# A change to a kernel

A Trainium2 kernel in raw Bass. Each change is traced through the code before it is run; then its result is given, and at the end why.

## The inputs

From the reference program:

~~~python
D_MODEL = 1024
BATCH = 1
SEQ = 1024
DEPTH = 1
DEC_BATCH = 8
DEC_SEQ = 4
PAST_LEN = 8192
PAGE_SIZE = 128
D_MIX = 2 * D_MODEL
D_SSM = D_MIX // 2
SSM_HEAD_DIM = 64
SSM_HEADS = D_SSM // SSM_HEAD_DIM
SSM_GROUPS = 2
HEADS_PER_GROUP = SSM_HEADS // SSM_GROUPS
SSM_STATE = 128
CONV_K = 4
C_CONV = D_SSM + 2 * SSM_GROUPS * SSM_STATE
SSD_CHUNK = 128
D_SG = D_MIX - D_SSM
SG_CHUNK = 128
SG_HEADS = 8
SG_HEAD_DIM = D_SG // SG_HEADS
IN_COLS = D_SSM + C_CONV + SSM_HEADS + 2 * D_SG
N_EXPERT_GROUPS = 4
EXPERTS_PER_GROUP = 8
N_EXPERTS = N_EXPERT_GROUPS * EXPERTS_PER_GROUP
TOP_K = 2
D_FF_EXPERT = D_MODEL // 2
MOE_BLOCK = 128
EPS = 1e-6
kernel_name = 'hymba_ssd_gmlp_hiermoe_step'
~~~

The reference program's inputs, by name, type and shape:

~~~text
x_prompt: float32 [1, 1024, 1024]
x_sample: float32 [8, 4, 1024]
state_conv: float32 [1, 8, 3, 1536]
state_ssm: float32 [1, 8, 2, 8, 64, 128]
norm_mix_w: float32 [1, 1024]
w_in: float32 [1, 1024, 4624]
conv_w: float32 [1, 4, 1536]
conv_b: float32 [1, 1536]
dt_bias: float32 [1, 16]
a_log: float32 [1, 16]
d_skip: float32 [1, 16]
ssm_norm_w: float32 [1, 1024]
sg_norm_w: float32 [1, 1024]
sg_w: float32 [1, 8, 128, 128]
sg_b: float32 [1, 8, 128]
w_out: float32 [1, 2048, 1024]
norm_ffn_w: float32 [1, 1024]
w_router_group: float32 [1, 1024, 4]
b_router_group: float32 [1, 4]
w_router_expert: float32 [1, 1024, 32]
b_router_expert: float32 [1, 32]
w_gate: float32 [1, 32, 1024, 512]
w_up: float32 [1, 32, 1024, 512]
w_down: float32 [1, 32, 512, 1024]
norm_final_w: float32 [1024]
~~~

## The kernel

This version passes the check below. Parts that the changes do not touch are left out, as marked.

~~~python
import math
from contextlib import ExitStack
import concourse.bass as bass
from concourse import mybir
ALU = mybir.AluOpType
ACT = mybir.ActivationFunctionType
AX = mybir.AxisListType
F32 = mybir.dt.float32
I32 = mybir.dt.int32
U32 = mybir.dt.uint32
F32R = mybir.dt.float32r
P = 128
D = 1024
KT = D // P
SEQ = 1024
DEC_B, DEC_S = 8, 4
TS = DEC_B * DEC_S
T = SEQ + TS
NT = SEQ // P
HEADS, HD, NSTATE, GROUPS = 16, 64, 128, 2
CONV_K = 4
C_CONV = D + 2 * GROUPS * NSTATE
SGH = 8
E, EG, EPG = 32, 4, 8
FF = D // 2
EPS = 1e-6
MAXBLK = -(-2 * T // P) + E
# ... lines 28 to 32 left out
CT_N = 12
N_TILES = 36
Q_Z, Q_V = 12, 20
def wait(eng, sem, value):
    if not (isinstance(value, int) and value <= 0):
        eng.wait_ge(sem, value)
def then_own(eng, ins, sem, value):
    ins.then_inc(sem, 1)
    eng.wait_ge(sem, value)
def rows_of(t):
    return TS if isinstance(t, int) and t == NT else P
def split_product(nc, acc, parts_l, parts_r, start, stop):
    (lh, ll), (rh, rl) = parts_l, parts_r
    nc.tensor.matmul(acc, lh, rh, start=start, stop=False)
    nc.tensor.matmul(acc, lh, rl, start=False, stop=False)
    return nc.tensor.matmul(acc, ll, rh, start=False, stop=stop)
# ... lines 49 to 53 left out
    def after(ins):
        done(ins)
        pool.wait_ge(C["const_made"], made[0])
    def select(t, pattern, base, mult, op=ALU.is_ge, fill=0.0):
        after(nc.gpsimd.affine_select(out=t, in_=t, compare_op=op, fill=fill, base=base, pattern=pattern,
                                      channel_multiplier=mult))
# ... lines 60 to 63 left out
    for name, step, mult, op in (("le", 1, -1, ALU.is_ge), ("lt", 1, -1, ALU.is_gt), ("gt", -1, 1, ALU.is_gt)):
# ... lines 65 to 88 left out
SMALL_AT = 152320
ARENA = 203904
TABLES_AT = 194560
PLACE_AT = SMALL_AT + 20480
GROUP = 3
def front(nc, A, S, C, bank):
    with ExitStack() as ctx:
        def sem(name):
            return ctx.enter_context(nc.semaphore(name))
        at = S["at"]
        used = [SMALL_AT]
        def own(name, shape, dt=F32):
            t = at(name, used[0], shape, dt)
            used[0] += -(-4 * math.prod(shape[1:]) // 32) * 32
            assert used[0] <= ARENA, (name, used[0])
            return t
# ... lines 105 to 145 left out
        tail = own("tail", [P, CT_N, DEC_B + 1, CONV_K - 1])
# ... lines 147 to 158 left out
        def late(name, shape):
            t = at(name, spare[0], shape)
            spare[0] += -(-4 * math.prod(shape[1:]) // 32) * 32
            assert spare[0] <= old_conv_at + 2464, name
            return t
# ... lines 164 to 168 left out
        run, dtk = S["run"], S["dtk"]
# ... lines 170 to 182 left out
        hn = [at("hn0", SMALL_AT, [P, D]), at("hn1", SMALL_AT + 7168, [P, D])]
        junk = at("junk", SMALL_AT + 11264, [P, D])
# ... lines 185 to 198 left out
        zeroed, consts_done = sem("zeroed"), sem("consts_done")
        out_stored = sem("front_out_stored")
# ... lines 201 to 205 left out
        yo_used, yd_used, gated, y_rms, yn_ready = (sem(n) for n in ("yo_used", "yd_used", "gated", "y_rms", "yn_ready"))
# ... lines 207 to 213 left out
        late_loaded = sem("late_loaded")
# ... lines 215 to 224 left out
        tail_stored, dve_own, act_own = sem("tail_stored"), sem("dve_own"), sem("act_own")
# ... lines 226 to 240 left out
        def rows(t):
            return slice(t * P, t * P + rows_of(t))
        block = ctx.enter_context(nc.Block())
        @block.sync
        def _(sp):
            def load_w(q):
                sp.dma_start(w[q % 2][:], A["w_in_tiles"][q]).then_inc(w_loaded[q % 2], 16)
            def load_x(t):
                src = xs if t == NT else xp[rows(t), :]
# ... lines 250 to 439 left out
        def _(pe):
# ... lines 441 to 473 left out
            def turn(q):
# ... lines 475 to 479 left out
                for g in range(3):
# ... lines 481 to 486 left out
                    for s in range(4 if g < 2 else 1):
                        t = 4 * g + s
                        r = rows_of(t)
                        dst = bank[3 + g][:, s * P:(s + 1) * P] if t < NT else bank[5][0:TS, 384:512]
                        last = nc.tensor.transpose(dst, feat[j][:, t * P:t * P + r], C["ident"][:])
# ... lines 492 to 506 left out
                last = nc.tensor.transpose(bank[6][0:r, 32 * t:32 * t + 32], dt_raw[:, rows(t)], C["ident"][0:32, 0:32])
# ... lines 508 to 514 left out
            for q in range(3, Q_V):
# ... lines 516 to 529 left out
                if q == Q_Z + 3:
                    pe.wait_ge(seg_ready, 1)
                    acc = bank[6][0:TS, :].rearrange("p (h l) -> p h l", h=HEADS)
# ... lines 533 to 564 left out
                        last = nc.tensor.transpose(banks[half][:, q * P:q * P + r], y_t[0:r, k * P:(k + 1) * P], C["ident"][0:r, 0:r])
                    last.then_inc(yT_psum, 1)
            for i in range(NT):
# ... lines 568 to 577 left out
                def sums(quarters):
                    for q in quarters:
                        if q >= 2:
                            pe.wait_ge(seg_exp, 4 * i + q)
                        acc = bank[6 + q % 2][:].rearrange("p (h l) -> p h l", h=4)
                        nc.tensor.matmul(acc, gt_r[:], seg_h[:, 4 * q:4 * q + 4, :], start=True, stop=False)
                        nc.tensor.matmul(acc, gt_r[:], seg_l[:, 4 * q:4 * q + 4, :], start=False, stop=True).then_inc(seg_psum, 1)
                def diag(hd):
# ... lines 586 to 668 left out
                        last = nc.tensor.transpose(banks[half][:, q * P:q * P + r], hn[t % 2][0:r, k * P:(k + 1) * P], C["ident"][0:r, 0:r])
# ... lines 670 to 676 left out
            def counts(g):
                pe.wait_ge(assigned, g + 1)
                acc = bank[7][:, 0:E * (GROUP + 1)].rearrange("p (t e) -> p t e", e=E)
# ... lines 680 to 743 left out
                                last = nc.tensor.transpose(bank[6 + c // 4][0:TS, (c % 4) * P:(c % 4 + 1) * P], yoT_s[:, c, :], C["ident"][:])
# ... lines 745 to 773 left out
        def _(act):
            links = [0]
            S["act_own"] = act_own, links
            def after(ins):
                links[0] += 1
                then_own(act, ins, act_own, links[0])
            def norm_stats(t):
# ... lines 781 to 784 left out
                nc.scalar.activation(stat[j][0:r, 1:2], stat[j][0:r, 0:1], ACT.Sqrt, bias=C["eps"][0:r, :],
                                     scale=1.0 / D).then_inc(rms_done, 1)
# ... lines 787 to 1018 left out
        def _(dve):
            for j in range(2):
                nc.vector.memset(raw[j][:, 0:3], 0.0).then_inc(zeroed, 1)
            links = [0]
# ... lines 1023 to 1026 left out
            def after(ins):
                linked(ins)
                dve.wait_ge(dve_own, links[0])
# ... lines 1030 to 1094 left out
            def dt_begin():
                dve.wait_ge(dt_psum, NB3 + 1)
                got = bank[6][:, 0:32 * (NT + 1)].rearrange("p (t c) -> p t c", c=32)
# ... lines 1098 to 1120 left out
                nc.vector.tensor_tensor(dta_s[:], dta_s[:], C["same"][:, 0:TS:DEC_S].unsqueeze(2).to_broadcast([TS, DEC_B, HEADS]),
                                        ALU.mult).then_inc(consts_done, 1)
# ... lines 1123 to 1196 left out
            for i in range(NT):
# ... lines 1198 to 1232 left out
                for g in range(GROUPS):
# ... lines 1234 to 1237 left out
                    ins = nc.vector.tensor_tensor(y[:, s], y[:, s], z[:, s], ALU.mult)
# ... lines 1239 to 1265 left out
            def finish_sg(t):
# ... lines 1267 to 1270 left out
                for q in range(2):
                    dve.wait_ge(sv_psum, 2 * t + q + 1)
                    hs = slice(4 * q, 4 * q + 4)
                    got = bank[6 + q][:].rearrange("p (h t) -> p h t", h=4)[:, :, 0:r]
                    if r == P:
                        ins = nc.vector.tensor_tensor(ysgt[:, hs, :], got, sgb[:, hs, :], ALU.add)
                    else:
                        for hh in range(4):
                            seqs = lambda s: s.rearrange("p (b s) -> p b s", s=DEC_S)
                            ins = nc.vector.tensor_tensor(seqs(ysgt[:, 4 * q + hh, 0:TS]), seqs(got[:, hh, :]),
# ... lines 1281 to 1327 left out
            def route(g):
                t0 = GROUP * g
                tiles = slice(t0, t0 + GROUP)
# ... lines 1331 to 1366 left out
            def gates(g):
                tiles = slice(GROUP * g, GROUP * (g + 1))
# ... lines 1369 to 1377 left out
                after(nc.vector.tensor_tensor(S["gate"][:, tiles, :], top, wide(r1[:, 3, :], 2), ALU.mult))
            def count(g):
                tiles = slice(GROUP * g, GROUP * (g + 1))
                dve.wait_ge(count_psum, g + 1)
                wait(dve, counted, g)
                got = bank[7][:, 0:E * (GROUP + 1)].rearrange("p (t e) -> p t e", e=E)
                after(nc.vector.tensor_tensor(S["before"][:, tiles, :], got[:, 0:GROUP, :], run[:].unsqueeze(1).to_broadcast([P, GROUP, E]), ALU.add))
                nc.vector.tensor_tensor(run[:], got[:, GROUP, :], run[:], ALU.add).then_inc(counted, 1)
            def place(g):
                tiles = slice(GROUP * g, GROUP * (g + 1))
                if g == 0:
                    dve.wait_ge(old_stored, 16 * DEC_B)
# ... lines 1390 to 1401 left out
                dve.wait_ge(dve_own, links[0])
# ... lines 1403 to 1421 left out
            for g in range(3):
                for k in range(16):
                    if g == 0:
                        if k == 0:
                            dve.wait_ge(late_loaded, 32)
# ... lines 1427 to 1464 left out
        def _(pool):
# ... lines 1466 to 1468 left out
            def store_turned(q, dst, col):
                j = 0 if q >= Q_V else q % 2
                pool.wait_ge(tr_free, 3 * turn_of(q) + 3)
                pool.dma_start(dst[0:SEQ, col:col + P].rearrange("(t p) c -> p t c", p=P), stage[j][:, 0:NT, :]).then_inc(stage_stored[j], 16)
                pool.dma_start(dst[SEQ:T, col:col + P], stage[j][0:TS, NT, :]).then_inc(stage_stored[j], 16)
            def segs(i):
                pool.wait_ge(seg_psum, 4 * i + 1)
                for seg, part in ((seg_h, dta_h), (seg_l, dta_l)):
                    ins = nc.gpsimd.tensor_tensor(seg[:], C["le"][:].unsqueeze(1).to_broadcast([P, HEADS, P]),
# ... lines 1478 to 1484 left out
            for q in range(Q_V - 1):
# ... lines 1486 to 1493 left out
                if q == Q_Z + 1:
                    pool.wait_ge(consts_done, N_CONSTS)
                    for seg, part in ((seg_hs, dta_h), (seg_ls, dta_l)):
                        ins = nc.gpsimd.tensor_tensor(seg[:], le_s[:].unsqueeze(1).to_broadcast([TS, HEADS, TS]),
# ... lines 1498 to 1512 left out
            for i in range(NT):
# ... lines 1514 to 1523 left out
                wait(pool, gated, i)
# ... lines 1525 to 1546 left out
def experts(nc, A, S, C, bank):
    with ExitStack() as ctx:
        def sb(name, shape, dt=F32):
            return ctx.enter_context(nc.sbuf_tensor(name, shape, dt))
        def sem(name):
            return ctx.enter_context(nc.semaphore(name))
        at = S["at"]
        used = [TABLES_AT]
        def own(name, shape, dt=F32):
            t = at(name, used[0], shape, dt)
            used[0] += -(-4 * math.prod(shape[1:]) // 32) * 32
            assert used[0] <= ARENA, (name, used[0])
            return t
        N_ASG = 2 * (NT + 1)
        over = own("over", [P, E, NT + 1])
        n_blk, blk_end, row0 = own("n_blk", [P, E]), own("blk_end", [P, E]), own("row0", [P, E])
# ... lines 1563 to 1573 stand in the diff
        wgu, wd, wgu_h = (S[n] for n in ("wgu", "wd", "wgu_h"))
        wgu_l = at("wgu_l", 104448, [P, KT, 2, FF], F32R)
# ... lines 1576 to 1584 stand in the diff
        src_ready, dst_ready, xg_loaded = sem("src_ready"), sem("dst_ready"), sem("xg_loaded")
        gu_split, gu_used = sem("gu_split"), sem("gu_used")
        down_high, down_split, down_used = sem("down_high"), sem("down_split"), sem("down_used")
        x_high, h_high = sem("xb_high"), sem("h_high")
        silu_done, hid_ready = sem("silu_done"), sem("hid_ready")
# ... lines 1590 to 1596 stand in the diff
            return eng.value_load(blk_i[0:1, MAXBLK:MAXBLK + 1], min_val=MINBLK - 3, max_val=MAXBLK - 3)
        @block.sync
        def _(sp):
            def expert(i):
                e = sp.value_load(blk_i[0:1, bass.ds(i, 1)], min_val=0, max_val=E - 1)
                return bass.ds(e, 1)
            def load_gate_up(i):
                e = expert(i)
                at = [held(sp, i * 4 + (p - 3)) for p in range(4)]
                for p in range(4):
                    wait(sp, gu_split, at[p])
                    sp.dma_start(wgu[:, 2 * p:2 * p + 2].rearrange("p k n f -> p (k n f)"), A["w_gate_up"][e, p].rearrange("e p f -> p (e f)")).then_inc(gate_up_loaded[p], 16)
            def load_down(i):
                e = expert(i)
                at = [held(sp, i * 4 + (p - 3)) for p in range(4)]
# ... lines 1612 to 1636 stand in the diff
                                    bounds_check=T - 1, oob_is_err=False).then_inc(xg_loaded, 16)
            m = blocks_but_three(pool)
            def gather(i):
                wait(pool, xg_loaded, i * 16)
                then_own(pool, nc.gpsimd.tensor_copy(src[:], of_row[:, 0, bass.ds(i, 1)]), src_ready, i)
                wait(pool, xT_psum, i * 2)
                pool.sem_inc(holder, 1)
                pool.indirect_dma_start(out=xg[:], out_offset=None, in_=S["hn"],
# ... lines 1645 to 1669 stand in the diff
                pe.wait_ge(xg_loaded, i * 16 + 16)
                wait(pe, xT_done, i)
                for half in range(2):
                    for q in range(4):
                        last = nc.tensor.transpose(bank[4 + half][:, q * P:(q + 1) * P], xg[:, (4 * half + q) * P:(4 * half + q + 1) * P],
                                                   C["ident"][:])
                    last.then_inc(xT_psum, 1)
            def gate_up(i):
                wait(pe, hid_ready, i)
                for k in range(KT):
                    if k % 2 == 0:
                        pe.wait_ge(gu_split, i * 4 + (k // 2 + 1))
# ... lines 1682 to 1686 left out
                    if k % 2:
                        last.then_inc(gu_used, 1)
            def turn_hid(i):
                pe.wait_ge(hid_ready, i + 1)
                for f in range(FF // P):
                    last = nc.tensor.transpose(bank[6][:, f * P:(f + 1) * P], hid[:, f * P:(f + 1) * P], C["ident"][:])
                last.then_inc(hT_psum, 1)
            def down(i, first=2, turn_hid_at=None):
                pe.wait_ge(hT_done, i + 1)
                parts = (hT_h, hT_l) if first == 2 else (last_h, last_l)
                wait(pe, y_done, i if first == 2 else 0)
                for f in range(FF // P):
                    if f == turn_hid_at:
                        turn_hid(i + 1)
                    pe.wait_ge(down_split, i * 4 + (f + 1))
# ... lines 1702 to 1704 left out
                                             start=(f == 0), stop=(f == FF // P - 1))
                    last.then_inc(down_used, 1)
            for a in range(N_ASG):
                if a % (2 * GROUP) == 0 and a < 4 * GROUP + 1:
                    pe.wait_ge(placed, 1 if a < 4 * GROUP else 2)
                r = P if a < 2 * NT else TS
# ... lines 1711 to 1717 stand in the diff
            gate_up(0)
            turn_x(1)
            turn_hid(0)
            with pe.Fori(1, m + 1) as i:
                gate_up(i)
                turn_x(i + 1)
                down(i - 1)
                turn_hid(i)
# ... lines 1726 to 1731 stand in the diff
                for p in pieces:
                    act.wait_ge(gate_up_loaded[p], i * 16 + 16)
                    wait(act, gu_used, i * 4 + (p - 3))
                    s = slice(2 * p, 2 * p + 2)
                    nc.scalar.copy(wgu_h[:, s], wgu[:, s]).then_inc(gu_high, 1)
            def high_down(i, pieces=range(4)):
                for p in pieces:
                    act.wait_ge(down_loaded[p], i * 16 + 16)
                    wait(act, down_used, i * 4 + (p - 3))
                    nc.scalar.copy(wd_h[:, p, :], wd[:, p, :]).then_inc(down_high, 1)
            def high_x(i):
                act.wait_ge(xT_psum, i * 2 + 2)
                wait(act, gu_used, i * 4)
                nc.scalar.copy(xh[:], S["banks45"][:].rearrange("p (k t) -> p k t", k=KT)).then_inc(x_high, 1)
            def silu(i):
                act.wait_ge(gu_used, i * 4 + 4)
                wait(act, hid_ready, i)
                nc.scalar.activation(act_g[:], bank[0][:, :], ACT.Silu).then_inc(silu_done, 1)
            def high_hid(i, part=hT_h):
                act.wait_ge(hT_psum, i + 1)
                wait(act, down_used, i * 4 if part is hT_h else 0)
                nc.scalar.copy(part[:], bank[6][:].rearrange("p (k t) -> p k t", k=4)).then_inc(h_high, 1)
            high_x(0)
            m = blocks_but_three(act) + 1
            def block_of(i):
                high_gate_up(i + 1, range(3))
                silu(i)
                high_x(i + 1)
                high_gate_up(i + 1, range(3, 4))
                high_down(i)
                high_hid(i)
            block_of(0)
            with act.Fori(1, m + 1) as i:
                block_of(i)
            silu(m + 1)
# ... lines 1767 to 1772 stand in the diff
            def after(ins):
                links[0] += 1
                then_own(dve, ins, chain, links[0])
            after(nc.vector.tensor_tensor(over[:], S["run"][:].unsqueeze(2).to_broadcast([P, E, NT + 1]),
                                          C["row_step"][:].unsqueeze(1).to_broadcast([P, E, NT + 1]), ALU.is_gt))
            after(nc.vector.tensor_reduce(n_blk[:], over[:], AX.X, ALU.add))
# ... lines 1779 to 1782 left out
            def blocks_of(a0, a1):
# ... lines 1784 to 1788 left out
                nc.vector.tensor_tensor(in_block[:, a0:a1, :], C["column_no"][:, 0:WIDE].unsqueeze(1).to_broadcast([P, n, WIDE]),
                                        of_block[:, a0:a1].unsqueeze(2).to_broadcast([P, n, WIDE]), ALU.is_equal).then_inc(placed, 1)
            def place_last():
# ... lines 1792 to 1796 left out
                tiles = slice(2 * GROUP, 3 * GROUP)
# ... lines 1798 to 1810 left out
            nc.vector.tensor_scalar(blk_i[:, MAXBLK:], blk_end[0:1, E - 1:E], -3.0, None, ALU.add).then_inc(table_ready, 1)
            after(nc.vector.tensor_scalar(ended[:], blk_end[0:MAXBLK, :], C["row_no"][0:MAXBLK, :], None, ALU.is_le))
            after(nc.vector.tensor_reduce(blk_col[:], ended[:], AX.X, ALU.add))
            nc.vector.tensor_scalar(blk_col[:], blk_col[:], float(E - 1), None, ALU.min).then_inc(blk_ready, 1)
            dve.wait_ge(rows_psum, 1)
            signed = of_row_f[:, 1, :]
            after(nc.vector.tensor_copy(signed, bank[0][:, 0:MAXBLK]))
            after(nc.vector.tensor_scalar(of_row_f[:, 2, :], signed, 0.0, float(4 * T), ALU.is_equal, ALU.mult))
            after(nc.vector.scalar_tensor_tensor(out=of_row_f[:, 0, :], in0=signed, scalar=-1.0, in1=signed, op0=ALU.mult, op1=ALU.max))
            after(nc.vector.scalar_tensor_tensor(out=of_row_f[:, 0, :], in0=of_row_f[:, 0, :], scalar=-1.0, in1=of_row_f[:, 2, :],
# ... lines 1821 to 1835 stand in the diff
                for p in pieces:
                    dve.wait_ge(gu_high, i * 4 + (p + 1))
                    s = slice(2 * p, 2 * p + 2)
                    nc.vector.tensor_tensor(wgu_l[:, s], wgu[:, s], wgu_h[:, s].bitcast(F32), ALU.subtract).then_inc(gu_split, 1)
            def low_x(i):
                dve.wait_ge(x_high, i + 1)
                nc.vector.tensor_tensor(xl[:], S["banks45"][:].rearrange("p (k t) -> p k t", k=KT), xh[:].bitcast(F32), ALU.subtract).then_inc(xT_done, 1)
            def low_down(i, pieces=range(4)):
                for p in pieces:
                    dve.wait_ge(down_high, i * 4 + (p + 1))
                    nc.vector.tensor_tensor(wd_l[:, p, :], wd[:, p, :], wd_h[:, p, :].bitcast(F32), ALU.subtract).then_inc(down_split, 1)
            def low_hid(i, parts=(hT_h, hT_l)):
                dve.wait_ge(h_high, i + 1)
                nc.vector.tensor_tensor(parts[1][:], bank[6][:].rearrange("p (k t) -> p k t", k=4), parts[0][:].bitcast(F32),
                                        ALU.subtract).then_inc(hT_done, 1)
# ... lines 1851 to 1854 left out
            def block_of(i, first=False):
                low_gate_up(i + 1, range(3))
                gated(i)
                low_x(i + 1)
                low_gate_up(i + 1, range(3, 4))
                low_down(i)
                if not first:
                    unload_y(i - 1)
                low_hid(i)
# ... lines 1864 to 1991 stand in the diff
        def sb(name, shape, dt=F32):
            return ctx.enter_context(nc.sbuf_tensor(name, shape, dt))
        C = {
            "ident": sb("ident", [P, P]), "eps": sb("eps", [P, 1]), "ones": sb("ones", [P, P]), "le": sb("le", [P, P]),
            "lt": sb("lt", [P, P]), "gt": sb("gt", [P, P]), "same": sb("same", [TS, TS]),
            "repeat": sb("repeat", [DEC_S, TS]),
            "expert_no": sb("expert_no", [P, E]), "row_step": sb("row_step", [P, NT + 1]),
            "row_no": sb("row_no", [P, 1]), "token_no": sb("token_no", [P, NT + 1, 2]), "column_no": sb("column_no", [P, P]),
            "const_made": ctx.enter_context(nc.semaphore("const_made")), "holder": ctx.enter_context(nc.semaphore("holder")),
# ... lines 2001 to 2003 left out
        bank = [pair[b // 2][:, 512 * (b % 2):512 * (b % 2 + 1)] for b in range(8)]
        S["banks23"], S["banks45"] = pair[1], pair[2]
        S["gate"] = sb("gate", [P, NT + 1, 2])
        S["hot"] = sb("hot", [P, NT + 1, 2, E])
        S["before"] = sb("before", [P, NT + 1, E])
        S["run"] = sb("run", [P, E])
# ... lines 2010 to 2012 left out
        def at(name, offset, shape, dt=F32):
            return nc.alloc_sbuf_tensor_at(name, shape, dt, offset=base + offset)
        S["at"] = at
        S["place"] = at("place", PLACE_AT, [P, 2 * (NT + 1), P], F32R)
        S["wgu"], S["wd"] = at("wgu", 0, [P, KT, 2, FF]), at("wd", 32768, [P, FF // P, D])
        S["wgu_h"] = at("wgu_h", 57344, [P, KT, 2, FF], F32R)
        for name, parts in (("gate_up_loaded", 4), ("down_loaded", 4)):
# ... lines 2020 to 2033 stand in the diff
    w = w_in[0]
    z, xbc, u, v = w[:, :COL_X], w[:, COL_X:COL_DT], w[:, COL_U:COL_U + D], w[:, COL_U + D:]
    pairs = [part[:, i * P:(i + 1) * P] for i in range(NT) for part in (v, u)]
    columns = np.concatenate([xbc, z, *pairs], axis=1)
    return {
        "x_prompt": x_prompt, "x_sample": x_sample,
# ... lines 2040 to 2054 left out
def kernel(**inputs):
# ... lines 2056 to 2060 left out
    arrays, A = {}, {}
    for name, a in laid_out(_np, **inputs).items():
        arrays[f"in_{name}"] = _np.ascontiguousarray(a)
        A[name] = nc.dram_tensor(f"in_{name}", a.shape, _mybir.dt.from_np(a.dtype), kind="ExternalInput").ap()
    for name, shape in OUTPUTS.items():
        A[name] = nc.dram_tensor(f"out_{name}", shape, F32, kind="ExternalOutput").ap()
    S = {name: nc.dram_tensor(f"scratch_{name}", shape, F32, kind='Internal').ap() for name, shape in SCRATCH.items()}
    program(nc, A, S)
    r = _run(nc, [arrays], core_ids=[0])
# ... lines 2070 to 2076 stand in the diff
~~~

## The check

Each version is built for the chip and then run in the instruction-level simulator with its race detector on. The run must end, and the outputs must be finite and agree with the reference within bounds. A version can fail by a data race, a semaphore race, a deadlock, NaN or inf, wrong values, a read of memory that it has not written, or a refusal by the build. The simulator fills memory that was never written with NaN and refuses most reads of bytes that still belong to an earlier tile.

## Change 1, to the kernel above

~~~diff
--- before.py
+++ after.py
@@ -1563,11 +1563,21 @@
         ended = own("ended", [MAXBLK, E])
         blk_col = own("blk_col", [MAXBLK, 1])
         blk_i = own("blk_i", [1, MAXBLK + 1], I32)
+        of_expert_at = used[0]
         of_expert, of_block = own("of_expert", [P, N_ASG, E]), own("of_block", [P, N_ASG])
         in_block = own("in_block", [P, N_ASG, WIDE], F32R)
         of_row_f = own("of_row_f", [P, 3, MAXBLK])
-        of_row = own("of_row", [P, 2, MAXBLK], I32)
+        of_row = own("of_row", [P, 3, MAXBLK], I32)
         src, dst = own("src", [P, 1], I32), own("dst", [P, 1], I32)
+        end_at = [of_expert_at]
+        def late(name, shape, dt=F32):
+            t = at(name, end_at[0], shape, dt)
+            end_at[0] += -(-4 * math.prod(shape[1:]) // 32) * 32
+            assert end_at[0] <= of_expert_at + 4 * N_ASG * E, name
+            return t
+        in_last, out_row_f = late("in_last", [P, NT + 1, 2]), late("out_row_f", [P, NT + 1])
+        out_row, late_row = late("out_row", [P, NT + 1], I32), late("late_row", [P, 2, 2], I32)
+        late_gate, st = late("late_gate", [P, 2, 2]), late("st_f", [P, NT + 3, 4])
         act_g, hid, xg = at("act_g", 49152, [P, FF]), at("hid", 51200, [P, FF]), at("xg", 53248, [P, D])
         xh, xl = at("xh_blk", 92160, [P, KT, P], F32R), at("xl_blk", 96256, [P, KT, P], F32R)
         yb = at("yb", 100352, [P, D])
@@ -1576,9 +1586,18 @@
         wd_h, wd_l = at("wd_h", 137216, [P, FF // P, D], F32R), at("wd_l", 153600, [P, FF // P, D], F32R)
         hT_h, hT_l = at("hT_h", 169984, [P, FF // P, P], F32R), at("hT_l", 172032, [P, FF // P, P], F32R)
         last_h, last_l = at("last_h", 92160, [P, FF // P, P], F32R), at("last_l", 96256, [P, FF // P, P], F32R)
+        w_final, h_first = at("w_final", 190464, [P, D]), at("h_first", 174080, [P, FIRST, D])
+        h_rest = at("h_rest", 0, [P, NT + 1 - FIRST, D])
+        yy = [at(f"yy{t}", o, [P, 2, D]) for t, o in enumerate((20480, 57344, 104448, 65536, 112640, 73728, 120832, 81920, 129024))]
+        junk = at("junkf", 169984, [P, D])
+        diag = [at("diag0", 90112, [P, 2, 2, P]), at("diag1", 49152, [P, 2, 2, P])]
+        h = [h_first[:, t, :] if t < FIRST else h_rest[:, t - FIRST, :] for t in range(NT + 1)]
+        h += [wgu[:, KT - 1].rearrange("p n f -> p (n f)"), xg[:]]
+        yy = [y[:] for y in yy] + [wd[:, 0:2, :], wd[:, 2:4, :]]
+        gate = [S["gate"][:, t, :] for t in range(NT + 1)] + [late_gate[:, j, :] for j in range(2)]
         table_ready = sem("table_ready")
         chain, begun = S["dve_own"]
-        blk_ready, blk_psum = sem("blk_ready"), sem("blk_psum")
+        blk_ready = sem("blk_ready")
         placed = sem("placed")
         zeroed, rows_psum, rows_ready = sem("zeroed"), sem("rows_psum"), sem("rows_ready")
         gate_up_loaded, down_loaded, gu_high = S["gate_up_loaded"], S["down_loaded"], S["gu_high"]
@@ -1590,7 +1609,21 @@
         xT_psum, xT_done = sem("xTb_psum"), sem("xTb_done")
         hT_psum, hT_done = sem("hT_psum"), sem("hT_done")
         y_done, y_stored = sem("y_done"), sem("y_stored")
+        loaded = [sem(f"final_loaded{t}") for t in range(NT)]
+        loaded, loaded_at = loaded + [loaded[1]], [48 + 32, 64, 32, 32, 32, 32, 32, 32, 64]
+        late_loaded, out_stored = sem("late_loaded"), sem("out_stored")
+        summed, rms, out_ready = (sem(n) for n in ("summed", "rms", "out_ready"))
+        diag_ready, pe_summed = sem("diag_ready"), sem("pe_summed")
         holder = C["holder"]
+        def live(t):
+            return TS if t == NT else P
+        def psum_of(t, half):
+            return bank[(0, 6, 2, 4)[ON_PE.index(t)] + half][:, :]
+        def is_loaded(eng, t):
+            if t <= NT:
+                eng.wait_ge(loaded[t], loaded_at[t])
+            else:
+                eng.wait_ge(late_loaded, 16 * 8)
         block = ctx.enter_context(nc.Block())
         def blocks_but_three(eng):
             eng.wait_ge(table_ready, 2)
@@ -1612,25 +1645,41 @@
                 for p in range(4):
                     wait(sp, down_split, at[p])
                     sp.dma_start(wd[:, p, :], A["w_down"][e, p * P:(p + 1) * P, :].rearrange("e p d -> p (e d)")).then_inc(down_loaded[p], 16)
+            for t in range(2):
+                rows, n = ((slice(0, SEQ), P), (slice(SEQ, T), TS))[t]
+                tiles = slice(0, NT) if t == 0 else slice(NT, NT + 1)
+                sp.dma_start(S["gates"][rows, :].rearrange("(t p) k -> p t k", p=n), S["gate"][0:n, tiles, :]).then_inc(loaded[0], 16)
             m = blocks_but_three(sp) + 1
             load_gate_up(1)
+            sp.wait_ge(rows_ready, 1)
+            sp.dma_start(w_final[:], A["norm_final_w"][0].partition_broadcast(P)).then_inc(loaded[0], 16)
+            for t in range(FIRST):
+                sp.dma_start(h[t], S["h"][t * P:t * P + P, :]).then_inc(loaded[t], 16)
             with sp.Fori(0, m) as i:
                 load_gate_up(i + 2)
                 load_down(i + 1)
+            def load_h(t):
+                sp.dma_start(h[t][0:live(t), :], S["h"][t * P:t * P + live(t), :]).then_inc(loaded[t], 16)
+            sp.wait_ge(gu_split, m * 4 + 8)
+            sp.sem_inc(holder, 1)
+            load_h(NT)
+            load_h(4)
             load_down(m + 1)
-            sp.dma_start(S["w_final"][:], A["norm_final_w"][0].partition_broadcast(P)).then_inc(S["final_loaded"][0], 16)
-            sp.wait_ge(rows_ready, 1)
-            for j in range(FIRST):
-                sp.dma_start(S["h_final"][:, j, :], S["h"][j * P:(j + 1) * P, :]).then_inc(S["final_loaded"][j], 16)
-            sp.wait_ge(gu_split, m * 4 + 8)
-            for t in range(FIRST, NT + 1):
-                sp.dma_start(S["h_late"][0:rows_of(t), t - FIRST, :], S["h"][t * P:t * P + rows_of(t), :]).then_inc(S["final_loaded"][t], 16)
+            for t in (5, 6, 7):
+                load_h(t)
+            picked = S["picked"].rearrange("(k t) d -> t k d", k=2)
             sp.wait_ge(y_stored, m * 16 + 32)
-            sp.sem_inc(holder, 1)
+            for t in (8, 1, 0, 2, 3, 4, 5, 6, 7):
+                used = 0 if t == 0 else (t + 1) // 2
+                if used:
+                    sp.wait_ge(gu_used, m * 4 + (4 + used))
+                sp.sem_inc(holder, 1)
+                sp.dma_start(yy[t][0:live(t)], picked[t * P:t * P + live(t)]).then_inc(loaded[t], 16)
         @block.gpsimd
         def _(pool):
             nc.gpsimd.memset(xg[:], 0.0).then_inc(zeroed, 1)
-            pool.wait_ge(zeroed, 1)
+            nc.gpsimd.memset(yb[:], 0.0).then_inc(zeroed, 1)
+            pool.wait_ge(zeroed, 2)
             pool.wait_ge(rows_ready, 1)
             pool.indirect_dma_start(out=xg[:], out_offset=None, in_=S["hn"],
                                     in_offset=bass.IndirectOffsetOnAxis(ap=of_row[:, 0, 0:1], axis=0),
@@ -1645,25 +1694,73 @@
                                         in_offset=bass.IndirectOffsetOnAxis(ap=src[:], axis=0),
                                         bounds_check=T - 1, oob_is_err=False).then_inc(xg_loaded, 16)
             def scatter(i):
-                wait(pool, y_stored, i * 16)
-                then_own(pool, nc.gpsimd.tensor_copy(dst[:], of_row[:, 1, bass.ds(i, 1)]), dst_ready, i + 1)
+                pool.wait_ge(y_stored, i * 16 + 32)
+                pool.sem_inc(holder, 1)
+                then_own(pool, nc.gpsimd.tensor_copy(dst[:], of_row[:, 1, bass.ds(i, 1)]), dst_ready, i + 3)
                 pool.wait_ge(y_done, i + 1)
                 pool.sem_inc(holder, 1)
                 pool.indirect_dma_start(out=S["picked"], out_offset=bass.IndirectOffsetOnAxis(ap=dst[:], axis=0),
                                         in_=yb[:], in_offset=None, bounds_check=2 * T - 1, oob_is_err=False).then_inc(y_stored, 16)
             gather(1)
+            for j in range(2):
+                if j:
+                    pool.wait_ge(y_stored, 16)
+                then_own(pool, nc.gpsimd.tensor_copy(dst[:], of_row[:, 1, bass.ds(m + (1 + j), 1)]), dst_ready, j + 1)
+                pool.indirect_dma_start(out=S["picked"], out_offset=bass.IndirectOffsetOnAxis(ap=dst[:], axis=0),
+                                        in_=yb[:], in_offset=None, bounds_check=2 * T - 1, oob_is_err=False).then_inc(y_stored, 16)
             gather(2)
             with pool.Fori(1, m + 1) as i:
                 gather(i + 2)
                 scatter(i - 1)
             scatter(m)
+            last = m + 2
+            pool.wait_ge(rows_ready, 2)
+            then_own(pool, nc.gpsimd.memset(late_gate[:], 0.0), zeroed, 3)
+            for j in range(2):
+                nc.gpsimd.tensor_copy(late_row[:, j, 0:1], of_row[:, 0, bass.ds(m + (1 + j), 1)]).then_inc(zeroed, 1)
+                nc.gpsimd.tensor_copy(late_row[:, j, 1:2], of_row[:, 2, bass.ds(m + (1 + j), 1)]).then_inc(zeroed, 1)
+            pool.wait_ge(zeroed, 7)
+            is_loaded(pool, 0)
+            def late_gather(j, out, table, k=0):
+                pool.indirect_dma_start(out=out, out_offset=None, in_=table,
+                                        in_offset=bass.IndirectOffsetOnAxis(ap=late_row[:, j, k:k + 1], axis=0),
+                                        bounds_check=(2 * T if k else T) - 1, oob_is_err=False).then_inc(late_loaded, 16)
+            def store(n):
+                t = ORDER[n]
+                r = live(t)
+                rows = out_row[0:r, t:t + 1] if t <= NT else late_row[:, t - NT - 1, 0:1]
+                pool.wait_ge(out_ready, n + 2)
+                pool.indirect_dma_start(out=A["y"], out_offset=bass.IndirectOffsetOnAxis(ap=rows, axis=0), in_=h[t][0:r, :],
+                                        in_offset=None, bounds_check=T - 1, oob_is_err=False).then_inc(out_stored, 16)
+            pool.wait_ge(gu_split, m * 4 + 12)
+            pool.sem_inc(holder, 1)
+            late_gather(0, h[NT + 1], S["h"])
+            for j in range(2):
+                late_gather(j, late_gate[:, j, :], S["gates"])
+            for n in range(STORED_FIRST):
+                store(n)
+            for t in range(NT + 1):
+                is_loaded(pool, t)
             scatter(m + 1)
-            last = m + 2
-            then_own(pool, nc.gpsimd.tensor_copy(src[:], of_row[:, 1, bass.ds(last, 1)]), dst_ready, last + 1)
+            then_own(pool, nc.gpsimd.tensor_copy(src[:], of_row[:, 1, bass.ds(last, 1)]), dst_ready, last + 3)
+            pool.wait_ge(y_stored, m * 16 + 64)
             pool.wait_ge(y_done, last + 1)
             pool.sem_inc(holder, 1)
             pool.indirect_dma_start(out=S["picked"], out_offset=bass.IndirectOffsetOnAxis(ap=src[:], axis=0),
                                     in_=xg[:], in_offset=None, bounds_check=2 * T - 1, oob_is_err=False).then_inc(y_stored, 16)
+            for n in range(STORED_FIRST, STORED_FIRST + 2):
+                store(n)
+            pool.wait_ge(down_split, m * 4 + 12)
+            pool.wait_ge(y_stored, m * 16 + 80)
+            pool.sem_inc(holder, 1)
+            for k in range(2):
+                late_gather(0, yy[NT + 1][:, k, :], S["picked"], k)
+            late_gather(1, h[NT + 2], S["h"])
+            for k in range(2):
+                late_gather(1, yy[NT + 2][:, k, :], S["picked"], k)
+            for n in range(STORED_FIRST + 2, NT + 3):
+                store(n)
+            pool.wait_ge(out_stored, 16 * (NT + 3))
         @block.tensor
         def _(pe):
             def turn_x(i):
@@ -1711,7 +1808,7 @@
                 last = nc.tensor.matmul(bank[0][:, 0:WIDE], S["place"][0:r, a, :], in_block[0:r, a, :], start=(a == 0), stop=(a == N_ASG - 1))
             last.then_inc(rows_psum, 1)
             pe.wait_ge(blk_ready, 1)
-            nc.tensor.matmul(bank[1][0:1, 0:MAXBLK], blk_col[:], C["ident"][0:MAXBLK, 0:MAXBLK], start=True, stop=True).then_inc(blk_psum, 1)
+            nc.tensor.matmul(bank[1][0:1, 0:MAXBLK], blk_col[:], C["ident"][0:MAXBLK, 0:MAXBLK], start=True, stop=True).then_inc(rows_psum, 1)
             pe.wait_ge(rows_ready, 1)
             m = blocks_but_three(pe) + 1
             turn_x(0)
@@ -1726,6 +1823,19 @@
             gate_up(m + 1)
             down(m, turn_hid_at=2)
             down(m + 1, first=4)
+            for n, t in enumerate(ON_PE):
+                is_loaded(pe, t)
+                if n == 0:
+                    pe.wait_ge(diag_ready, 8)
+                    pe.wait_ge(hT_done, m + 2)
+                if n >= 2:
+                    pe.wait_ge(y_done, m + (n - 1))
+                for half in range(2):
+                    s = slice(half * 512, (half + 1) * 512)
+                    acc = psum_of(t, half)
+                    nc.tensor.matmul(acc, C["ident"][:], h[t][:, s], start=True, stop=False)
+                    nc.tensor.matmul(acc, diag[n // 2][:, n % 2, 0, :], yy[t][:, 0, s], start=False, stop=False)
+                    nc.tensor.matmul(acc, diag[n // 2][:, n % 2, 1, :], yy[t][:, 1, s], start=False, stop=True).then_inc(pe_summed, 1)
         @block.scalar
         def _(act):
             def high_gate_up(i, pieces):
@@ -1767,6 +1877,25 @@
             high_down(m + 1, range(2))
             high_hid(m + 1, last_h)
             high_down(m + 1, range(2, 4))
+            act_own, links = S["act_own"]
+            def after(ins):
+                links[0] += 1
+                then_own(act, ins, act_own, links[0])
+            act.wait_ge(down_used, m * 4 + 4)
+            act.sem_inc(holder, 1)
+            for t in ORDER:
+                r = live(t)
+                if t in ON_PE:
+                    for half in range(2):
+                        act.wait_ge(pe_summed, 2 * ON_PE.index(t) + half + 1)
+                        after(nc.scalar.activation(junk[:, half * 512:(half + 1) * 512], psum_of(t, half), ACT.Square,
+                                                   accum_out=st[:, t, 2 * half:2 * half + 1]))
+                    after(nc.scalar.activation(st[:, t, 2:3], st[:, t, 2:3], ACT.Identity, bias=C["eps"][:], scale=1.0 / D))
+                    nc.scalar.activation(st[:, t, 1:2], st[:, t, 0:1], ACT.Sqrt, bias=st[:, t, 2:3], scale=1.0 / D).then_inc(rms, 1)
+                else:
+                    act.wait_ge(summed, ON_DVE.index(t) + 1)
+                    after(nc.scalar.activation(junk[0:r, :], h[t][0:r, :], ACT.Square, accum_out=st[0:r, t, 0:1]))
+                    nc.scalar.activation(st[0:r, t, 1:2], st[0:r, t, 0:1], ACT.Sqrt, bias=C["eps"][0:r, :], scale=1.0 / D).then_inc(rms, 1)
         @block.vector
         def _(dve):
             links = begun
@@ -1821,15 +1950,16 @@
                                                  op0=ALU.add, op1=ALU.add))
             after(nc.vector.tensor_scalar(of_row_f[:, 2, :], signed, 0.0, float(T), ALU.is_lt, ALU.mult))
             after(nc.vector.tensor_tensor(of_row_f[:, 1, :], of_row_f[:, 0, :], of_row_f[:, 2, :], ALU.add))
-            nc.vector.tensor_copy(of_row[:], of_row_f[:, 0:2, :]).then_inc(rows_ready, 1)
-            dve.wait_ge(blk_psum, 1)
+            nc.vector.tensor_copy(of_row[:, 0:2, :], of_row_f[:, 0:2, :]).then_inc(rows_ready, 1)
+            dve.wait_ge(rows_psum, 2)
             nc.vector.tensor_copy(blk_i[:, 0:MAXBLK], bank[1][0:1, 0:MAXBLK]).then_inc(table_ready, 1)
+            nc.vector.tensor_scalar(of_row[:, 2, :], of_row_f[:, 0, :], float(T), None, ALU.add).then_inc(rows_ready, 1)
             def gated(i):
                 dve.wait_ge(silu_done, i + 1)
                 wait(dve, hT_psum, i)
                 nc.vector.tensor_tensor(hid[:], act_g[:], bank[1][:, :], ALU.mult).then_inc(hid_ready, 1)
             def unload_y(i):
-                wait(dve, y_stored, i * 16)
+                dve.wait_ge(y_stored, i * 16 + 32)
                 dve.wait_ge(down_used, i * 4 + 4)
                 nc.vector.tensor_copy(yb[:], S["banks23"][:]).then_inc(y_done, 1)
             def low_gate_up(i, pieces):
@@ -1864,128 +1994,79 @@
             block_of(0, first=True)
             with dve.Fori(1, m + 1) as i:
                 block_of(i)
-            gated(m + 1)
-            low_down(m + 1, range(2))
-            low_hid(m + 1, (last_h, last_l))
-            unload_y(m)
-            low_down(m + 1, range(2, 4))
-            dve.wait_ge(down_used, (m + 1) * 4 + 4)
-            nc.vector.tensor_copy(xg[:], S["banks45"][:]).then_inc(y_done, 1)
-FIRST = 4
-ON_PE = [1, 3, 5, 7]
-ORDER = [8, 0, 1, 2, 3, 4, 5, 6, 7]
-def combine(nc, A, S, C, bank):
-    with ExitStack() as ctx:
-        def sb(name, shape, dt=F32):
-            return ctx.enter_context(nc.sbuf_tensor(name, shape, dt))
-        def sem(name):
-            return ctx.enter_context(nc.semaphore(name))
-        at = S["at"]
-        yy = [at(f"yy{t}", 49152 + 8192 * t, [P, 2, D]) for t in range(NT + 1)]
-        h = [S["h_final"][:, t, :] if t < FIRST else S["h_late"][:, t - FIRST, :] for t in range(NT + 1)]
-        w = S["w_final"]
-        junk = at("junkf", 122880, [P, D])
-        st = at("st_f", 126976, [P, NT + 1, 4])
-        diag = at("diag", 20480, [P, len(ON_PE), 2, P])
-        loaded, loaded_at = S["final_loaded"], [48, 64, 32, 32, 32, 32, 32, 32, 64]
-        out_stored = sem("out_stored")
-        summed, rms, out_ready = (sem(n) for n in ("summed", "rms", "out_ready"))
-        diag_ready, pe_summed = sem("diag_ready"), sem("pe_summed")
-        on_dve = [t for t in ORDER if t not in ON_PE]
-        block = ctx.enter_context(nc.Block())
-        @block.sync
-        def _(sp):
-            for t in (8, 1, 0, 3, 2, 5, 4, 7, 6):
-                r = rows_of(t)
-                sp.dma_start(yy[t][0:r], S["picked"].rearrange("(k t) d -> t k d", k=2)[t * P:t * P + r]).then_inc(loaded[t], 16)
-        @block.gpsimd
-        def _(pool):
-            for n, t in enumerate(ORDER):
-                r = rows_of(t)
-                pool.wait_ge(out_ready, n + 1)
-                dst = A["y_sample"] if r == TS else A["y_prompt"][t * P:t * P + r, :]
-                pool.dma_start(dst, h[t][0:r, :]).then_inc(out_stored, 16)
-            pool.wait_ge(out_stored, 16 * (NT + 1))
-        def psum_of(t, half):
-            return bank[2 * (ON_PE.index(t) % 4) + half]
-        @block.tensor
-        def _(pe):
-            pe.wait_ge(diag_ready, 2 * len(ON_PE))
-            for n, t in enumerate(ON_PE):
-                pe.wait_ge(loaded[t], loaded_at[t])
-                for half in range(2):
-                    s = slice(half * 512, (half + 1) * 512)
-                    acc = psum_of(t, half)[:, :]
-                    nc.tensor.matmul(acc, C["ident"][:], h[t][:, s], start=True, stop=False)
-                    nc.tensor.matmul(acc, diag[:, n, 0, :], yy[t][:, 0, s], start=False, stop=False)
-                    nc.tensor.matmul(acc, diag[:, n, 1, :], yy[t][:, 1, s], start=False, stop=True).then_inc(pe_summed, 1)
-        @block.scalar
-        def _(act):
-            act_own, links = S["act_own"]
-            def after(ins):
-                links[0] += 1
-                then_own(act, ins, act_own, links[0])
-            for t in ORDER:
-                r = rows_of(t)
-                if t in ON_PE:
-                    for half in range(2):
-                        act.wait_ge(pe_summed, 2 * ON_PE.index(t) + half + 1)
-                        after(nc.scalar.activation(junk[:, half * 512:(half + 1) * 512], psum_of(t, half)[:, :], ACT.Square,
-                                                   accum_out=st[:, t, 2 * half:2 * half + 1]))
-                    after(nc.scalar.activation(st[:, t, 2:3], st[:, t, 2:3], ACT.Identity, bias=C["eps"][:], scale=1.0 / D))
-                    nc.scalar.activation(st[:, t, 1:2], st[:, t, 0:1], ACT.Sqrt, bias=st[:, t, 2:3], scale=1.0 / D).then_inc(rms, 1)
-                else:
-                    act.wait_ge(summed, on_dve.index(t) + 1)
-                    after(nc.scalar.activation(junk[0:r, :], h[t][0:r, :], ACT.Square, accum_out=st[0:r, t, 0:1]))
-                    nc.scalar.activation(st[0:r, t, 1:2], st[0:r, t, 0:1], ACT.Sqrt, bias=C["eps"][0:r, :], scale=1.0 / D).then_inc(rms, 1)
-        @block.vector
-        def _(dve):
-            dve_own, links = S["dve_own"]
-            def after(ins):
-                links[0] += 1
-                then_own(dve, ins, dve_own, links[0])
+            def make_diag(n):
+                for k in range(2):
+                    nc.vector.tensor_scalar(diag[n // 2][:, n % 2, k, :], C["ident"][:], gate[ON_PE[n]][:, k:k + 1], None, ALU.mult).then_inc(diag_ready, 1)
             def add(t):
-                r = rows_of(t)
-                dve.wait_ge(loaded[t], loaded_at[t])
+                r = live(t)
+                is_loaded(dve, t)
                 for k in range(2):
-                    ins = nc.vector.scalar_tensor_tensor(out=h[t][0:r, :], in0=yy[t][0:r, k, :], scalar=S["gate"][0:r, t, k:k + 1],
+                    ins = nc.vector.scalar_tensor_tensor(out=h[t][0:r, :], in0=yy[t][0:r, k, :], scalar=gate[t][0:r, k:k + 1],
                                                          in1=h[t][0:r, :], op0=ALU.mult, op1=ALU.add)
                     if k == 0:
                         after(ins)
                     else:
                         ins.then_inc(summed, 1)
             def norm(t):
-                r = rows_of(t)
+                r = live(t)
                 dve.wait_ge(rms, ORDER.index(t) + 1)
                 after(nc.vector.reciprocal(st[0:r, t, 3:4], st[0:r, t, 1:2]))
                 if t in ON_PE:
                     for half in range(2):
                         s = slice(half * 512, (half + 1) * 512)
-                        ins = nc.vector.scalar_tensor_tensor(out=h[t][:, s], in0=psum_of(t, half)[:, :], scalar=st[:, t, 3:4], in1=w[:, s],
+                        ins = nc.vector.scalar_tensor_tensor(out=h[t][:, s], in0=psum_of(t, half), scalar=st[:, t, 3:4], in1=w_final[:, s],
                                                              op0=ALU.mult, op1=ALU.mult)
                 else:
-                    ins = nc.vector.scalar_tensor_tensor(out=h[t][0:r, :], in0=h[t][0:r, :], scalar=st[0:r, t, 3:4], in1=w[0:r, :],
+                    ins = nc.vector.scalar_tensor_tensor(out=h[t][0:r, :], in0=h[t][0:r, :], scalar=st[0:r, t, 3:4], in1=w_final[0:r, :],
                                                          op0=ALU.mult, op1=ALU.mult)
                 ins.then_inc(out_ready, 1)
-            for n, t in enumerate(ON_PE):
-                for k in range(2):
-                    nc.vector.tensor_scalar(diag[:, n, k, :], C["ident"][:], S["gate"][:, t, k:k + 1], None, ALU.mult).then_inc(diag_ready, 1)
+            flat_last = in_last[:].rearrange("p t k -> p (t k)")
+            after(nc.vector.tensor_scalar(flat_last, of_block[:], 2.0, blk_end[:, E - 1:E], ALU.add, ALU.is_ge))
+            after(nc.vector.tensor_reduce(out_row_f[:], in_last[:], AX.X, ALU.max))
+            after(nc.vector.tensor_scalar(out_row_f[:], out_row_f[:], float(4 * T), -1.0, ALU.mult, ALU.add))
+            nc.vector.tensor_tensor(out_row[:], out_row_f[:], C["token_no"][:, :, 0], ALU.add).then_inc(out_ready, 1)
+            make_diag(0)
+            make_diag(1)
+            gated(m + 1)
+            low_down(m + 1, range(2))
+            low_hid(m + 1, (last_h, last_l))
+            dve.wait_ge(hid_ready, m + 2)
+            make_diag(2)
+            make_diag(3)
+            unload_y(m)
+            low_down(m + 1, range(2, 4))
             add(NT)
+            dve.wait_ge(down_used, (m + 1) * 4 + 4)
+            nc.vector.tensor_copy(xg[:], S["banks45"][:]).then_inc(y_done, 1)
+            add(1)
+            norm(NT)
             add(0)
-            norm(NT)
-            for t in range(2, NT, 2):
-                add(t)
-                norm(t - 2)
-                norm(t - 1)
-            norm(NT - 2)
-            norm(NT - 1)
+            norm(1)
+            norm(0)
+            add(3)
+            norm(2)
+            norm(3)
+            add(5)
+            norm(4)
+            norm(5)
+            norm(6)
+            add(9)
+            norm(7)
+            norm(9)
+            add(10)
+            norm(10)
+FIRST = 4
+ON_PE = [2, 4, 6, 7]
+ON_DVE = [8, 1, 0, 3, 5, 9, 10]
+ORDER = [8, 1, 0, 2, 3, 4, 5, 6, 7, 9, 10]
+STORED_FIRST = 2
 OUTPUTS = {
-    "y_prompt": (SEQ, D), "y_sample": (TS, D), "conv_tail": (P, CT_N, DEC_B + 1, CONV_K - 1),
+    "y": (T, D), "conv_tail": (P, CT_N, DEC_B + 1, CONV_K - 1),
     "ssm_prompt": (NSTATE, D), "ssm_sample": (DEC_B, NSTATE, D), "sg_v_sample": (TS, D),
 }
 SCRATCH = {
     "z": (T, D), "xb": (T, D + GROUPS * NSTATE), "bct": (2 * GROUPS * NSTATE, T), "uT": (D, T), "v": (T, D), "yT": (D, T),
-    "h": (T, D), "hn": (T, D), "picked": (2 * T, D),
+    "h": (T, D), "hn": (T, D), "picked": (2 * T, D), "gates": (T, 2),
 }
 def program(nc, A, S):
     with ExitStack() as ctx:
@@ -2020,14 +2101,7 @@
             S[name] = [ctx.enter_context(nc.semaphore(f"{name}{p}")) for p in range(parts)]
         S["gu_high"] = ctx.enter_context(nc.semaphore("gu_high"))
         front(nc, A, S, C, bank)
-        S["w_final"] = at("w_final", 190464, [P, D])
-        S["h_final"] = at("h_final", 174080, [P, FIRST, D])
-        S["h_late"] = at("h_late", 0, [P, NT + 1 - FIRST, D])
-        late = [ctx.enter_context(nc.semaphore(f"f_loaded{t}")) for t in (4, 5, 7, 6)]
-        first = [ctx.enter_context(nc.semaphore(f"final_loaded{j}")) for j in range(FIRST)]
-        S["final_loaded"] = first + [late[0], late[1], late[3], late[2], first[1]]
         experts(nc, A, S, C, bank)
-        combine(nc, A, S, C, bank)
 def laid_out(np, x_prompt, x_sample, state_conv, state_ssm, norm_mix_w, w_in, conv_w, conv_b, dt_bias, a_log, d_skip,
              ssm_norm_w, sg_norm_w, sg_w, sg_b, w_out, norm_ffn_w, w_router_group, b_router_group, w_router_expert,
              b_router_expert, w_gate, w_up, w_down, norm_final_w):
@@ -2070,7 +2144,7 @@
     got = {name: r.results[0][f"out_{name}"] for name in OUTPUTS}
     tail = got["conv_tail"].transpose(2, 3, 1, 0).reshape(1, DEC_B + 1, CONV_K - 1, C_CONV)
     state = (GROUPS, HEADS // GROUPS, HD, NSTATE)
-    return (got["y_prompt"].reshape(1, SEQ, D), got["y_sample"].reshape(DEC_B, DEC_S, D), tail[:, 0:1],
+    return (got["y"][0:SEQ].reshape(1, SEQ, D), got["y"][SEQ:].reshape(DEC_B, DEC_S, D), tail[:, 0:1],
             got["ssm_prompt"].T.reshape(1, 1, *state), tail[:, 1:],
             got["ssm_sample"].transpose(0, 2, 1).reshape(1, DEC_B, *state),
             got["sg_v_sample"].reshape(1, DEC_B, DEC_S, D))
~~~

### Trace

1. Hunks in order.
- Tables: `of_row` grows to three planes; the `late` tables overlay `of_expert`.
- Buffers: `w_final`, `h_first`, `h_rest`, eleven `yy`, `junk`, `diag`, and `h[9]`, `h[10]` in `wgu` and `xg`. `blk_psum` is removed.
- Semaphores: `loaded`, `out_stored` and others move into `experts`.
- SP: stores `gates`, loads `h` and `yy`.
- Pool: zeroes `yb`, makes two zero scatters, late gathers and indirect stores.
- PE: sums in banks 0/1, 6/7, 2/3, 4/5. ACT: norms. DVE: `out_row`, diagonals, adds, norms.
- `combine` is removed; outputs merge into `y`.

2. Space. MAXBLK = 17+32 = 49. The `late` cursor adds 96+64+64+32+32+192 = 480 bytes, against 4·18·32 = 2304. The `own` total from 194560 without `in_block` is 1152+384+128+32+224+2304+96+608+608+64 = 5600; the limit is 9344, leaving 3744 for `in_block`, so WIDE up to 52 fits. WIDE is in left-out lines; 49 or 50 would fit.

3. Block numbering. Pool's printed `m = blocks_but_three(pool)` is nblk-3, while SP, PE and ACT add 1, giving nblk-2. DVE's loop calling `low_gate_up(i + 1)` fits nblk-2 too. Thus SP's `gu_split, m * 4 + 8` and Pool's `m * 4 + 12` both mean all blocks split.

4. Overlays. `h_rest` 0-20480, `yy0` 20480-28672 and `h[9]` 28672-32768 share `wgu`; all follow the final `gu_split`. `yy1,3,5,7` cover the four 8192-byte pieces of `wgu_h`, and `yy2,4,6,8` those of `wgu_l`. `used = (t + 1) // 2` gives 1,1,2,2,3,3,4,4, and SP waits for `gu_used` at m·4+4+used, exactly the end of that piece in block m+1.
`h_first` at 174080 overlaps `place` (172800-182016), but SP waits for `rows_ready` 1, which follows `rows_psum`. `diag0` occupies 90112-92160, between `wgu_h` and `xh`. `diag1` replaces `act_g` after `dve.wait_ge(hid_ready, m + 2)`. `junk` replaces the hT pair after `down_used, m * 4 + 4`; block m+1 uses `last_h`/`last_l`.

5. Are unwritten rows of `picked` read by the main `yy` loads? SP waits for m·16+32, meaning two zero scatters plus blocks 0..nblk-3. Rows of the last two blocks were filled by the zero scatters with `of_row[:, 1, bass.ds(m + (1 + j), 1)]`, so every row is finite. `yb` was zeroed and `pool.wait_ge(zeroed, 2)` orders that. `unload_y(0)` waits for 32 before overwriting `yb`. Closed.

6. Can a later scatter overlap those loads in DRAM? Pool executes `is_loaded(pool, t)` for all nine tiles before `scatter(m + 1)`, block nblk-2. Counts: `loaded[0]` receives 32 gates, 16 weight, 16 h and 16 yy = 80; `loaded[1]` receives tiles 1 and 8, 64; others 32. These are full totals; the Trainium skill's DMA page warns that with two DMAs in flight on one semaphore a smaller count can pass before the earlier one has fully landed.

7. Index counts. `dst_ready`: zero copies 1,2; scatter i gives i+3; the last gives m+5 = last+3. `y_stored` m·16+64 covers scatter(m+1), and m·16+80 all m+5 scatters. `zeroed` is 2, then 3, then 7. `late_loaded` receives 1+2+2+1+2 = 8 DMAs, matching `16 * 8`. Eleven stores match `16 * (NT + 3)`.

8. Late tiles. `late_row` holds token and token+T; `of_row[:, 2, :]` is guarded by `rows_ready` 2. Both picked gathers follow every scatter and the last `down_split`, so `wd` is free; `xg` is free after its scatter. Padding indices skip, leaving finite weights or activations and zero gates, so no NaN follows. `late_gate` is initialised before its gathers, and `gates` were stored before `is_loaded(pool, 0)`.

9. Does a main tile store an incomplete token? `of_block + 2 >= blk_end` selects the last two blocks, and max over k marks the token. The row becomes 4T-1 plus the token number; otherwise -1 plus it. The decode of `of_row` subtracts 1 from the magnitude, so the token number is one-based there. A marked row exceeds `T - 1` and is skipped. Its late tile writes it.

10. PSUM. The first PE sum waits for eight diagonals, the last four made after `gated(m + 1)`, so banks 0/1 are drained by ACT and DVE; `hT_done, m + 2` frees bank 6. For n=2, `y_done` m+1 frees 2/3; for n=3, m+2 frees 4/5. The merged `rows_psum` has PE increments in completion order, and DVE's first reading is bank 0, not PE's bank 1.

11. Deadlock trial. DVE does add 8, copies `xg`, add 1, norm 8, add 0, norm 1, norm 0, add 3, norm 2, and so on. `ON_DVE` and `ORDER` match this. Pool's first two stores need `out_ready` 2 and 3, from norms 8 and 1. SP's loads need blocks only through pool `m`, already scattered, so the adds can run. Stores of tiles 0 and 2 need 4 and 5, produced before `add(9)`. Neither waits on the late gather. No cycle.

12. Output DRAM order. Stores to `y` are not separated by `out_stored`. Main rows are disjoint, and marked rows are absent. Could tiles 9 and 10 both contain one token? Yes, when its two experts own the two last blocks. Store 10 waits only for `out_ready` 12, which DVE gives independently of store 9's completion. The DMA page says DMAs on one queue are not ordered in their writes, so this is an unfenced pair of writes.
Both tiles gather the same h, gates and completed picked rows, and perform the same operations, so they write identical bytes and either order leaves the right row. Whether the detector objects depends on whether such a token exists and on how it treats indirect writes of one queue; neither is printed.

13. Removed blocks. `combine` brought a Block boundary; each of its cross-engine needs now has one of the waits above. New operands are legal: Pool touches only SBUF, DVE takes one PSUM input, and PE reads SBUF.

14. Weighing. The lifetimes, totals and queue order close. The riskiest overlay, the early read of `picked`, is closed by the zero scatters and `is_loaded(pool, t)`. The remaining exposure is the identical duplicate row in late stores, a possible data race rather than a wrong value. The forecast is a pass, with that reservation.

Verdict before the run: it passes the check (chance of passing: 62 in 100).

### Result

The version failed with a data race.

~~~text
RaceCondition: Single-core race (core 0)
WRITE(out_y) without proper synchronization with prior op WRITE(out_y) that updates out_stored to 160, but this WRITE only waited on out_stored >= 64. Both are SDMA packets (numbered per (queue, engine) ring, over the whole run, in the order their producers registered them): prior is packet #139 on SWDGE queue 0 (qPoolDynamic) engine 0; current is packet #140 on SWDGE queue 0 (qPoolDynamic) engine 0: same ring (engine 0), but no packet from #139 up to (not including) #140 carries DMB or WB, and a bit on the later packet itself orders nothing before it. Remedy: DMB or WB on the earlier packet ( [cut]
Prior Instruction I-9447 :  PL DMACopy out=[dt.float32@out_y_set:[[1024, 1056], [1, 1024]]] in=[dt.float32@wgu_50_set+7168:[[8192, 128], [1, 1024]], dt.int32@late_row_8898_set:[[4, 128], [1, 1]], R[Pool_val_1055_9445]] queue=qPoolDynamic mode=Copy oob_is_err=False cce_op=AluOpType.bypass single_packet=False ant_dge_precooked=False  update:S[out_stored]+=16
Current Instruction I-9451 :  PL DMACopy out=[dt.float32@out_y_set:[[1024, 1056], [1, 1024]]] in=[dt.float32@xg_8903_set:[[1024, 128], [1, 1024]], dt.int32@late_row_8898_set+2:[[4, 128], [1, 1]], R[Pool_val_1055_9449]] queue=qPoolDynamic mode=Copy oob_is_err=False cce_op=AluOpType.bypass single_packet=False ant_dge_precooked=False  update:S[out_stored]+=16
~~~

## Trying a fix

Step 12 found it. Prior I-9447 is `store(9)`, raising `out_stored` to 160; current I-9451 is `store(10)`, credited with only 64. The cut message names `out_y`, packets #139 and #140. Before its store, tile 10 needs `out_stored` 160; the zero scatters already wait.

~~~diff
--- before.py
+++ after.py
@@ -1730,4 +1730,6 @@
                 r = live(t)
                 rows = out_row[0:r, t:t + 1] if t <= NT else late_row[:, t - NT - 1, 0:1]
+                if n == NT + 2:
+                    pool.wait_ge(out_stored, 16 * n)
                 pool.wait_ge(out_ready, n + 2)
                 pool.indirect_dma_start(out=A["y"], out_offset=bass.IndirectOffsetOnAxis(ap=rows, axis=0), in_=h[t][0:r, :],
~~~

At the last store, n is 10, and the ten earlier stores contribute exactly 160, so a full count orders `store(10)` after `store(9)` and all main stores. Those stores need nothing issued later, so no cycle arises; the final total stays 176. Main rows and late rows are disjoint, and each late block holds a token once. The residual risk is a hidden fault in the final checks or in left-out code. Chance of passing: 88 in 100.

The patched version passed the check.

The run confirms that the added wait removes the reported race and that no other finding follows; the patched version was not run on a chip. The patch cures the fault. It gives up the overlap of the last store with the earlier ones still in flight, although only the store of tile 9 can share a row with it.

## Why change 1 failed

The deciding rule comes from the message and the Trainium skill's DMA page: on one ring a later packet's write is not ordered after an earlier packet's write, and across engines nothing is ordered. The full count of the completion semaphore supplies the order.

On a chip the shared row gets identical bytes from both stores: the same h, gates and picked rows go through the same operations. Either order leaves the right value by the code (not run), so only the checker objects. The original kernel wrote disjoint `y_prompt` slices and `y_sample`.

The trace in hindsight. Step 12 reached the very pair and called it "an unfenced pair of writes". It then closed on equal bytes and on the detector's treatment being unprinted. The check fails a version for a data race and prints no exemption for equal values, so that argument answers only the chip question.

Whether a shared token exists depends on the routing, but the changed code provides for it: `in_last` is reduced by `ALU.max` over both assignments, and each late tile gathers both picked rows. Nothing printed excludes a token in both tiles. Step 14 is wrong where it says that the "queue order" closes, since step 12 had left this pair open; it then forecast a pass in spite of the exposure. The patched version passed with nothing but the missing wait added.

The counts in steps 2, 4, 5 and 7 recompute correctly. Step 13's claim about the needs of the removed block is not what failed. The unmet need is a new one, because the two late tiles can share a row of `y`.

To carry over. When disjoint stores become indirect ones whose index sets can share a row, look for a completion wait between each pair that can collide; one queue does not supply it, and equal bytes do not satisfy a race check.
